# A change to a kernel

A Trainium2 kernel in Tile. Each change is traced through the code before it is run; then its result is given, and at the end why.

## The inputs

From the reference program:

~~~python
D_MODEL = 2048
BATCH = 1
SEQ = 256
DEPTH = 2
CHUNK = 64
Q_BLOCK = 128
N_A = DEPTH // 2
N_B = DEPTH - N_A
RWKV_HEAD = 64
RWKV_HEADS = D_MODEL // RWKV_HEAD
DECAY_LORA = max(32, int(round(1.8 * D_MODEL ** 0.5 / 32)) * 32)
AAA_LORA = max(32, int(round(1.8 * D_MODEL ** 0.5 / 32)) * 32)
GN_EPS = 64e-5
DIFF_HEADS = D_MODEL // 256
DIFF_HEAD_DIM = D_MODEL // DIFF_HEADS // 2
SUBLN_EPS = 1e-5
DEEPNORM_ALPHA = (2.0 * DEPTH) ** 0.25
DEEPNORM_BETA = (8.0 * DEPTH) ** -0.25
LN_EPS = 1e-5
DEPTH_2 = 1
NSA_HEADS = 8
NSA_KV_GROUPS = 2
NSA_HG = NSA_HEADS // NSA_KV_GROUPS
NSA_DK = 128
NSA_WIDTH = NSA_HEADS * NSA_DK
KV_W = NSA_KV_GROUPS * NSA_DK
CMP_BLOCK = 32
CMP_STRIDE = 16
SEL_BLOCK = 64
SEL_TOPN = 16
WINDOW = 512
FORCE = 1e4
NEG = -1e30
RET_HEADS = 4
RET_DK = 256
RET_DV = 256
RET_WIDTH = RET_HEADS * RET_DV
RET_CHUNK = 128
ROPE_BASE = 10000.0
GN_EPS_2 = 1e-6
MIX_WIDTH = NSA_WIDTH + RET_WIDTH
T5_BUCKETS = 32
T5_MAX_DIST = 128
D_FF = 4 * D_MODEL
def setup_inputs(seed=0):
    out = dict(first_inputs(seed))
    for name, value in second_inputs(seed + 1).items():
        if name != "x":
            out[name + "_2"] = value
    return out
def setup_inputs(seed=0):
    import zlib
    import numpy as np
    out = dict(_drawn_inputs(seed))
    spreads = {}
    factors = {'a_mu_lora': 3.639,
     'a_w1': 8.0,
     'a_w2': 8.0,
     'a_k_k': 5.708,
     'a_k_a': 3.93,
     'a_gn_g': 4.117,
     'a_gn_b': 8.0,
     'b_lambda': 8.0,
     'b_subln_g': 5.415,
     'cmp_pe_k_2': 8.0,
     'cmp_b1_k_2': 51.568,
     'cmp_b1_v_2': 8.0}
    for name, (base, spread) in spreads.items():
        noise = np.random.default_rng([zlib.crc32(name.encode()), seed]).standard_normal(out[name].shape)
        drawn = base * np.exp(spread * noise) if base else spread * noise
        out[name] = __import__('jax').numpy.asarray(drawn.astype(out[name].dtype))
    for name, factor in factors.items():
        out[name] = (out[name] * factor).astype(out[name].dtype)
    return out
~~~

## The kernel

This version passes the check below. Parts that the changes do not touch are left out, as marked.

~~~python
import math
from contextlib import ExitStack
import numpy as np
import concourse.bass as bass
import concourse.tile as tile
from concourse import mybir
F32 = mybir.dt.float32
FR = mybir.dt.float32r
AF = mybir.ActivationFunctionType
OP = mybir.AluOpType
AX = mybir.AxisListType.X
PS = bass.MemoryType.PSUM
DRAM = bass.MemoryType.DRAM
D = 2048
T = 256
KT = 16
ALPHA = 4.0 ** 0.25
LN_EPS = 1e-5
GN_EPS = 64e-5
# ... lines 20 to 28 stand in the diff
    c = {}
    p = np.arange(128)
    c["ident"] = np.eye(128, dtype=np.float32)
    same = (p[:, None] // 64) == (p[None, :] // 64)
    incl = same & (p[:, None] <= p[None, :])
# ... lines 34 to 40 stand in the diff
    c["id16"] = np.broadcast_to(np.eye(16, dtype=np.float32).reshape(1, 256), (128, 256))
    k = np.arange(256)
    dist = []
    for tt, hi in ((0, 128), (1, 256)):
        q = tt * 128 + p
        d = np.abs(q[:, None] - k[None, :hi]).astype(np.float64)
        dist.append(np.where(k[None, :hi] // 64 <= q[:, None] // 64, d, 1e32))
    c["dist"] = np.concatenate(dist, 1).astype(np.float32)
    inv = 10000.0 ** (-np.arange(0, 256, 2, dtype=np.float64) / 256)
    inv = inv.astype(np.float32).astype(np.float64)
    ang = (np.arange(256, dtype=np.float64)[:, None] * inv[None, :]).astype(np.float32).astype(np.float64)
    c["cos"] = np.cos(ang).reshape(2, 128, 128).transpose(1, 0, 2).reshape(128, 256).astype(np.float32)
    c["sin"] = np.sin(ang).reshape(2, 128, 128).transpose(1, 0, 2).reshape(128, 256).astype(np.float32)
    dec_r = []
    for h in range(4):
        lg = math.log(1.0 - 2.0 ** (-5.0 - h))
        m, q = p[:, None].astype(np.float64), np.arange(256)[None, :]
        full = np.where(q >= m, np.exp(np.maximum(q - m, 0) * lg), 0.0) / 16.0
        dec_r.append(np.concatenate([full, full[:, :128]], 1))
    c["ret"] = np.concatenate(dec_r, 1).astype(np.float32)
    c["v31"] = (p >= 31).astype(np.float32)[:, None]
    off, parts = {}, []
    n = 0
    for name, a in c.items():
        off[name] = (n, a.shape[1])
        parts.append(a)
        n += a.shape[1]
    pack = np.ascontiguousarray(np.concatenate(parts, 1), dtype=np.float32)
    rel = 255 - np.arange(384)
    nn = np.maximum(rel, 0)
    nf = np.maximum(nn, 1).astype(np.float32)
    large = 16 + (np.log(nf / np.float32(16)) / np.float32(np.log(128 / 16)) * np.float32(16)).astype(np.int32)
    large = np.minimum(large, 31)
    bucket = np.where(nn < 16, nn, large)
    onehot = np.zeros((33, 384), np.float32)
# ... lines 76 to 78 left out
    return pack, off, onehot
_PACK, _OFF, _ONEHOT = const_tables()
def body(tc, I, out, dbg=None, stop=99):
    nc = tc.nc
    V, S, G, PE = nc.vector, nc.scalar, nc.gpsimd, nc.tensor
    dbg = dbg or {}
    with ExitStack() as ctx:
# ... lines 86 to 90 left out
        sm = ctx.enter_context(tc.tile_pool(name="sm", bufs=2))
# ... lines 92 to 94 left out
        def mbank(*dims):
            t = pm.tile([128, 512], F32, tag="m", name="m")
            if dims:
                n = int(np.prod(dims))
                names = "abcd"[:len(dims)]
                return t[:, :n].rearrange(
                    f"p ({' '.join(names)}) -> p {' '.join(names)}", **{k: v for k, v in zip(names, dims)})
            return t
# ... lines 103 to 105 left out
        def const(name, pool=cst, eng=None):
            o, n = _OFF[name]
            t = pool.tile([128, n], F32, tag="c_" + name, name="c_" + name)
            (eng or S).dma_start(t, I["consts"][:, o:o + n])
            return t
        def load(pool, name, src, shape, eng=None, **kw):
            t = pool.tile(shape, F32, tag=name, name=name, **kw)
            (eng or S).dma_start(t, src)
            return t
        def bc_rows(src, n):
            return bass.AP(tensor=src.tensor, offset=src.offset, ap=[[0, 128], [1, n]])
# ... lines 117 to 121 left out
        S.copy(warm, mhalf)
        lnc = cst.tile([128, 15, KT], F32, name="lnc")
        def rpow(dst, src, n):
            G.tensor_tensor(dst, src, mhalf.to_broadcast([128, n]), op=OP.pow)
        def transpose(dst, src, n=128):
            PE.transpose(dst, src, ident[:n, :n])
# ... lines 128 to 134 left out
        def split_from(hlx, g, ks, ts, src):
            h, l = hlx.h[g][:, ks, ts], hlx.l[g][:, ks, ts]
            S.copy(h, src)
            V.tensor_sub(l, src, h.bitcast(F32))
        def tok_to_hl(hlx, g, src, tts=(0, 1)):
            if hlx.h[g] is None:
                hlx.alloc(g)
            for tt in tts:
                p = mbank(4, 128)
                for i in range(4):
                    transpose(p[:, i], src[:, tt, 128 * i:128 * i + 128])
                split_from(hlx, g, slice(0, 4), slice(128 * tt, 128 * tt + 128), p)
# ... lines 147 to 156 left out
        def in_turn(gens):
            live, waiting = [], list(gens)
            while live or waiting:
                if waiting:
                    live.append(waiting.pop(0))
                live = [g for g in live if next(g, "end") is None]
                if live or waiting:
                    yield
# ... lines 165 to 167 left out
        def dense(hlx, w, n=512, ks=None, hook=None):
            acc = [pa.tile([128, 512], F32, tag="acc", name="acc") for _ in range(2)]
            ks = ks or list(range(KT))
            for q in range(0, len(ks), 2):
# ... lines 172 to 174 left out
                for i in range(2):
                    wh = hl.tile([128, 512], FR, tag="wh", name="wh")[:, :n]
                    wl = hl.tile([128, 512], FR, tag="wl", name="wl")[:, :n]
                    S.copy(wh, r[:, i])
                    V.tensor_sub(wl, r[:, i], wh.bitcast(F32))
                    k = ks[q + i]
                    g, kk = divmod(k, 4)
                    first, last = q + i == 0, q + i == len(ks) - 1
                    for tt in range(2):
                        sl = slice(128 * tt, 128 * tt + 128)
                        a, b = hlx.h[g][:, kk, sl], hlx.l[g][:, kk, sl]
                        o = acc[tt][:, :n]
                        PE.matmul(o, a, wh, start=first, stop=False)
                        PE.matmul(o, a, wl, start=False, stop=False)
                        PE.matmul(o, b, wh, start=False, stop=last)
# ... lines 190 to 193 left out
        def norm_between(hlo, w, evac, finish, hlx, src, gain, offset, w_next, wp):
            def tr(g, tt):
                def go(acc):
                    if hlx.h[g] is None:
                        hlx.alloc(g)
                    p = mbank(4, 128)
# ... lines 200 to 202 left out
                    for i in range(4):
                        c = slice(4 * g + i, 4 * g + i + 1)
                        if offset is None:
                            S.activation(y[:, i], p[:, i], AF.Copy, scale=gain[:, c])
                        else:
                            S.activation(y[:, i], p[:, i], AF.Identity, scale=gain[:, c], bias=offset[:, c])
                    split_from(hlx, g, slice(0, 4), slice(128 * tt, 128 * tt + 128), y)
# ... lines 210 to 224 left out
        def residual_ln(res_block, dst):
            stats = sm.tile([128, 2, 4, 6], F32, tag="st", name="st", bufs=1)
# ... lines 227 to 240 left out
        def gain_rows(dst, gain, offset, after=None):
            for j in range(4):
                for tt in range(2):
                    def piece(j=j, tt=tt):
                        d = dst[:, tt, 512 * j:512 * j + 512]
                        E = (G, V)[j % 2]
                        E.tensor_mul(d, d, gain[j])
                        E.tensor_add(d, d, offset[j])
                        if after:
                            after(tt, j)
                    side.append(piece)
# ... lines 252 to 261 left out
        def lag_block(hlx, w, store, hooks, place=0):
            lag = min(LAG, len(store) + 2)
            acc = [pa.tile([128, 512], F32, tag="acc", name="acc") for _ in range(2)]
            parts = {}
            def products(tt, k):
                g, kk = divmod(k, 4)
                sl = slice(128 * tt, 128 * tt + 128)
                a, b = hlx.h[g][:, kk, sl], hlx.l[g][:, kk, sl]
                wh, wl = parts[k]
                PE.matmul(acc[tt], a, wh, start=k == 0, stop=False)
                PE.matmul(acc[tt], a, wl, start=False, stop=False)
                PE.matmul(acc[tt], b, wh, start=False, stop=k == KT - 1)
            for step in range(KT + lag):
# ... lines 275 to 277 left out
                if step < KT:
# ... lines 279 to 288 left out
                    S.copy(wh, raw[:, step % 2])
                    V.tensor_sub(wl, raw[:, step % 2], wh.bitcast(F32))
                    parts[step] = wh, wl
                    products(0, step)
                if step >= lag:
                    products(1, step - lag)
# ... lines 295 to 301 left out
        with ExitStack() as actx:
            ap1 = actx.enter_context(tc.tile_pool(name="ap1", bufs=1))
            ap2 = actx.enter_context(tc.tile_pool(name="ap2", bufs=2))
# ... lines 305 to 307 left out
            for g in range(4):
                if g % 2 == 0:
                    x2g = ap1.tile([128, 2, 4, T], F32, tag=f"AT{g // 2}", name="xg")
                xg.append(x2g[:, g % 2])
# ... lines 312 to 318 left out
            for g in range(4):
                xx = ap2.tile([128, 4, T], F32, tag=("ZR", "KBt")[g // 2], name="xxg", bufs=(3, 2)[g // 2])
                xxg.append(xx)
                E = G if g else V
                for i in range(0, 4, 2):
                    E.tensor_sub(xx[:, i:i + 2, 1:], xg[g][:, i:i + 2, :T - 1], xg[g][:, i:i + 2, 1:])
                    E.tensor_scalar(xx[:, i:i + 2, 0:1], xg[g][:, i:i + 2, 0:1], -1.0, None, op0=OP.mult)
            turns = [0]
            def mix_place():
                turns[0] += 1
                tag = ("ms", "M", "Y", "sig", "Ei")[turns[0] % 5]
                return ap1.tile([128, 2, T], F32, tag=tag, name="ms")
            def mix(dst, x, xx, which, k):
                V.scalar_tensor_tensor(dst, xx, muP[:, which, k:k + 1], x, op0=OP.mult, op1=OP.add)
            def mix_pair(which, q):
                ms = mix_place()
                g, h = divmod(q, 2)
# ... lines 336 to 338 left out
            def mixed(which, ahead=8):
                hx = HL()
                def pair(q):
                    if q % 2 == 0:
                        hx.alloc(q // 2)
                    split_from(hx, q // 2, slice(2 * (q % 2), 2 * (q % 2) + 2), slice(0, T), mix_pair(which, q))
                left = list(range(ahead, 8))
# ... lines 346 to 353 left out
            def mixed_again(which):
                hx = HL()
                for q in range(8):
                    xt = ap2.tile([128, 2, T], F32, tag="k0", name="xt")
                    S.dma_start(xt, I["xT"][:, 2 * q:2 * q + 2])
                    xx = ap1.tile([128, 2, T], F32, tag="xx", name="xx")
# ... lines 360 to 363 left out
                    ms = ap1.tile([128, 2, T], F32, tag="ms", name="ms")
                    for i in range(2):
                        mix(ms[:, i], xt[:, i], xx[:, i], which, 2 * q + i)
                    split_from(hx, q // 2, slice(2 * (q % 2), 2 * (q % 2) + 2), slice(0, T), ms)
# ... lines 368 to 370 left out
            def r_block(j, hook=None):
                acc = dense(hx, I["w_r"][j], hook=hook)
                rT = ap1.tile([128, 4, T], F32, tag="E", name="rT")
                def turn(tt, e):
                    p = mbank(4, 128)
# ... lines 376 to 381 left out
                for tt in range(2):
                    e = ap2.tile([128, 512], F32, tag="k0", name="ev")
                    S.copy(e, acc[tt])
                    soon.append(lambda tt=tt, e=e: turn(tt, e))
            hw = ap1.tile([97, T], F32, name="hw")
            ha = ap1.tile([96, T], F32, name="ha")
            V.memset(hw[96:97], 1.0)
            pt = [mbank(256), mbank(256)]
            def low_rank(q, li):
                w1 = ap1.tile([128, 2, 128], F32, tag="pr", name="lw1")
                S.dma_start(w1, I[("w1", "a1")[li]][:, 2 * q:2 * q + 2])
                wp = ap1.tile([128, 2, 2, 128], FR, tag=("f", "tha")[li], name="lwp")
                S.copy(wp[:, 0], w1)
                V.tensor_sub(wp[:, 1], w1, wp[:, 0].bitcast(F32))
                ms = mix_pair(4 + li, q)
                mh = ap2.tile([128, 2, T], FR, tag="k1", name="mh")
                ml = ap2.tile([128, 2, T], FR, tag="yb", name="ml")
                S.copy(mh, ms)
                V.tensor_sub(ml, ms, mh.bitcast(F32))
                for i in range(2):
                    for n, (a, b) in enumerate(((0, mh), (0, ml), (1, mh))):
                        PE.matmul(pt[li], wp[:, a, i], b[:, i], start=q + i + n == 0, stop=q == 7 and i + n == 3)
            def low_rank_end():
                S.activation(hw[:96], pt[0][:96], AF.Tanh)
                S.copy(ha, pt[1][:96])
# ... lines 407 to 409 left out
            for q in range(8):
                for li in range(2):
                    side.append(lambda q=q, li=li: low_rank(q, li))
                    side.append(lambda: None)
            side.append(low_rank_end)
            for j in range(1, 4):
                r_block(j)
            a0h = ap1.tile([128, KT], F32, name="a0h")
            kah = ap1.tile([128, KT], F32, name="kah")
            kab = ap1.tile([128, KT], F32, name="kab")
# ... lines 420 to 422 left out
            rkm = ap1.tile([128, KT + 24, 2], F32, name="rkm")[:, :KT]
# ... lines 424 to 426 left out
            hx, _ = mixed(1)
            def k_block(j):
                acc = dense(hx, I["w_k"][j])
                kkb = ap1.tile([128, 512], F32, tag="xx", name="kkb")
                S.dma_start(kkb, bc_rows(I["k_k"][512 * j:512 * j + 512], 512))
                kT = ap1.tile([128, 4, T], F32, tag="E", name="kT")
                kkT = ap1.tile([128, 4, T], F32, tag="KB", name="kkT")
                def turn(tt, w, src, dst, cp):
                    p = mbank(4, 128)
# ... lines 436 to 441 left out
                for tt in range(2):
                    k0 = ap2.tile([128, 8, 64], F32, tag="k0", name="k0")
                    k1 = ap2.tile([128, 512], F32, tag="k1", name="k1")
                    k0f = k0.rearrange("p a n -> p (a n)")
                    V.tensor_mul(k0f, acc[tt], kkb)
                    S.copy(k1, acc[tt])
                    sq = ap1.tile([128, 8, 64], F32, tag="sq8", name="sq8")
                    S.activation(sq, k0, AF.Square)
                    ss = sm.tile([128, 8], F32, tag="ss", name="ss")
                    V.reduce_sum(ss, sq, axis=AX)
                    V.tensor_scalar(ss, ss, 1e-24, None, op0=OP.max)
                    rpow(ss, ss, 8)
                    G.tensor_mul(k0, k0, ss[:, :, None].to_broadcast([128, 8, 64]))
                    soon.append(lambda tt=tt, k1=k1: turn(tt, 1, k1, kT, S.copy))
                    later.append(lambda tt=tt, k0f=k0f: turn(tt, 2, k0f, kkT, V.tensor_copy))
                soon.extend(later)
            for j in range(4):
                k_block(j)
            hx, _ = mixed(2)
            vs = []
            def v_block(j, hook):
                acc = dense(hx, I["w_v"][j], hook=hook)
# ... lines 464 to 471 stand in the diff
            S.dma_start(trif, I["consts"][:, _OFF["tri"][0]:_OFF["mask_a"][0]])
            S.copy(tri, trif)
            d2s = [da.tile([2, 16, 4160], F32, name=f"d2_{i}") for i in range(2)]
            zt = ap1.tile([128, 1040], F32, tag="AT0", name="zt")
# ... lines 476 to 481 stand in the diff
                cols = slice(256 * gi, 256 * gi + 256)
                rkl = load(ap2, "rkl", rkd[gi // 2][:, :, u], [128, 3, 2, T], S)
                rj, kg, kkg = rkl[:, 0], rkl[:, 1], rkl[:, 2]
                w2 = load(ap2, "w2", I["w2"][:, :, cols], [97, 2, 256], S)
                zp = mbank(2, 256)
                for tt in range(2):
                    PE.matmul(zp[:, tt], hw[:, 128 * tt:128 * tt + 128], w2[:, 0], start=True, stop=True)
                sl = ap1.tile([128, 2, 256], FR, tag="tha", name="sl")
                sig = ap1.tile([128, 2, 256], F32, name="sig")
                S.activation(sig, zp, AF.Tanh, scale=0.5)
                V.tensor_scalar(sig, sig, 0.5, 0.5, op0=OP.mult, op1=OP.add)
                sh = ap1.tile([128, 2, 256], FR, tag="f", name="sh")
                S.copy(sh, sig)
                V.tensor_sub(sl, sig, sh.bitcast(F32))
                yield 0.9
                E = ap1.tile([128, 2, 2, 2, 128], F32, tag="E", name="E")
                Ei = ap1.tile([128, 2, 2, 128], F32, tag="Ei", name="Ei")
                dec = math.exp(-0.5)
                for ct in range(2):
                    ep = mbank(2, 2, 128)
                    for tt in range(2):
                        for i, part in enumerate((sh, sl)):
                            PE.matmul(ep[:, tt], part[:, tt, 128 * ct:128 * ct + 128], tri, start=i == 0, stop=i == 1)
                    S.activation(E[:, ct], ep, AF.Exp, scale=-dec)
                    S.activation(Ei[:, ct], ep[:, :, 0], AF.Exp, scale=dec)
                PC = sm.tile([128, 2, 4], F32, tag="PC", name="PC", bufs=4)
                V.tensor_copy(PC.rearrange("p c (t e) -> p c t e", t=2), E[:, :, :, 0, 63::64])
                yield 0.9
                zp = mbank(2, 256)
                tha = ap1.tile([128, 2, 256], F32, tag="tha", name="tha")
                f = ap1.tile([128, 2, 256], F32, tag="f", name="f")
                for ct in range(2):
                    PE.matmul(zp[:, ct], w2[:96, 1, 128 * ct:128 * ct + 128], ha, start=True, stop=True)
                for ct in range(2):
                    c = c0 + ct
                    S.activation(tha[:, ct], zp[:, ct], AF.Tanh, bias=a0h[:, c:c + 1], scale=0.5)
                    V.tensor_scalar(f[:, ct], tha[:, ct], kah[:, c:c + 1], kab[:, c:c + 1],
                                    op0=OP.mult, op1=OP.add)
                yield 0.9
                KB = ap1.tile([128, 2, 2, 4, 64], F32, tag="KB", name="KB")
                ZR = ap2.tile([128, 2, 2, 4, 64], F32, tag="ZR", name="ZR", bufs=3)
                q4 = lambda t: t.rearrange("p c t (e n) -> p (c t) e n", e=2)
                KBs = KB.rearrange("p c t s n -> p (c t) s n")
                ZRs = ZR.rearrange("p c t s n -> p (c t) s n")
                c4 = lambda t: t.rearrange("p c (t e n) -> p (c t) e n", t=2, e=2)
                kp = f
                V.tensor_mul(kp, kg, f)
                V.tensor_mul(KBs[:, :, 0::3], c4(kp), q4(Ei))
                ba = tha
                V.scalar_tensor_tensor(ba, tha, 1.0, kkg, op0=OP.add, op1=OP.mult)
# ... lines 532 to 552 stand in the diff
                        PE.matmul(bp[:, tt, 2 * ct:2 * ct + 2], rj[:, ct, 128 * tt:128 * tt + 128],
                                  rkm[:, 2 * gi + ct], start=True, stop=True)
                bon = sm.tile([128, 2, 4], F32, tag="bon", name="bon", bufs=4)
                V.tensor_copy(bon, bp)
                d1 = dr.tile([16, 4160], F32, tag="d1", name="d1")
                ATe = AT.rearrange("p a (t e) n -> p (a t) e n", e=2)
# ... lines 559 to 565 stand in the diff
                blk = [[1040, 64], [64, 16], [1, 16]]
                nc.sync.dma_start(A16, bass.AP(tensor=d1.tensor, offset=d1.offset, ap=blk))
                G.tensor_copy(X16[:, 0].rearrange("p a b -> p (a b)"), id16)
                for s in range(15):
                    n, w = 15 - s, s + 1
                    G.tensor_mul(pr[:, :n, :w], A16[:, s, s + 1:, None].to_broadcast([64, n, w]),
                                 X16[:, 0, s:s + 1, :w].to_broadcast([64, n, w]))
                    G.tensor_add(X16[:, 0, s + 1:, :w], X16[:, 0, s + 1:, :w], pr[:, :n, :w])
                G.tensor_copy(X16[:, 1], X16[:, 0].rearrange("p a b -> p b a"))
                d2 = d2s[gi % 2]
                for v in range(2):
                    G.dma_start(bass.AP(tensor=d2.tensor, offset=d2.offset + v * 66560, ap=blk), X16[:, v])
                W["p", gi] = dict(KB=KB, ZR=ZR, AT=AT, ATe=ATe, PC=PC, bon=bon, d2=d2)
                yield 0.1
            def wkv_products(gi, W, KB, ZR, AT, ATe, PC, bon, d2):
                KBt = ap2.tile([128, 2, 4, 128], F32, tag="KBt", name="KBt")
                for ct in range(2):
                    p = mbank(4, 128)
                    for i in range(4):
# ... lines 585 to 590 stand in the diff
                    nc.sync.dma_start(xd[B].rearrange("p v m t -> p (v m) t"),
                                bass.AP(tensor=d2.tensor, offset=d2.offset + 4160 * eo,
                                        ap=[[64, 64], [8320, 16], [1, 64]]))
                if gi == 0:
# ... lines 595 to 656 stand in the diff
                        for ct in range(2):
                            PE.matmul(sp[:, ct], KBt[:, ct, ci], VU[:, tt, eo, 2 * ct:2 * ct + 2],
                                      start=True, stop=True)
                        Sn = ap2.tile([128, 2, 128], F32, tag="St", name="St")
                        src = sp
                        if ci:
                            V.tensor_add(Sn, sp, St)
                            src = Sn
# ... lines 665 to 689 stand in the diff
                V.tensor_add(y8, y8, st[:, 0, :, None].to_broadcast([128, 8, 64]))
                V.tensor_scalar(st[:, 1], st[:, 1], 1.0 / 64, GN_EPS, op0=OP.mult, op1=OP.add)
                rpow(st[:, 1], st[:, 1], 8)
                E.tensor_mul(y8, y8, st[:, 1, :, None].to_broadcast([128, 8, 64]))
                gn = ap2.tile([128, 2, 256], F32, tag="k1", name="gn")
                G.dma_start(gn, bass.AP(tensor=I["gn"].tensor, offset=I["gn"].offset + 256 * gi,
                                        ap=[[0, 128], [D, 2], [1, 256]]))
                y2 = yb.rearrange("p t a n -> p t (a n)")
                E.tensor_mul(y2, y2, gn[:, 0:1].to_broadcast([128, 2, 256]))
                E.tensor_add(y2, y2, gn[:, 1:2].to_broadcast([128, 2, 256]))
                for tt in range(2):
                    V.tensor_mul(vg[:, tt], vg[:, tt], bon[:, tt, :, None].to_broadcast([128, 4, 64]))
                E.tensor_add(vo[:, :, cols], vo[:, :, cols], y2)
                yield 0.1
            def g_block(j, hook=None, before=None):
                acc = dense(hx, I["w_g"][j], hook=hook)
                before()
                for tt in range(2):
                    th = ap2.tile([128, 512], F32, tag="k0", name="th")
                    S.activation(th, acc[tt], AF.Tanh, scale=0.5)
                    V.scalar_tensor_tensor(th, th, 1.0, acc[tt], op0=OP.add, op1=OP.mult)
                    o = vo[:, tt, 512 * j:512 * j + 512]
                    V.scalar_tensor_tensor(o, o, 0.5, th, op0=OP.mult, op1=OP.mult)
            W = {}
            def begin(gi):
                return wkv_prepare(gi, W)
            def products(gi):
                yield from wkv_products(gi, W, **W.pop(("p", gi)))
            def run(gi):
                while len(vs) <= gi // 2:
                    yield None
                yield from wkv_run(gi, W, **W.pop(gi))
            def finish(gi):
                yield from wkv_finish(gi, **W.pop(("f", gi)))
                W["done"] = gi
# ... lines 725 to 730 stand in the diff
                    m = min(live, key=lambda x: (x[0], x[1]))
                    try:
                        w = next(m[2])
                        m[0] += (w or 0) / m[3]
                        yield w
                    except StopIteration:
                        live.remove(m)
# ... lines 738 to 751 stand in the diff
                yield from finish(7)
            steps = program()
            state = dict(spent=0.0, given=0.0)
            def step():
                try:
                    w = next(steps)
                    state["spent"] = max(state["spent"], state["given"]) if w is None else state["spent"] + w
                    return True
                except StopIteration:
                    return False
            def hook():
                state["given"] += PLAN / (8 * KT)
                while state["spent"] < state["given"] and step():
                    pass
            for j in range(4):
                v_block(j, hook)
            hx = mixed_again(3)
            def done_to(gi):
                while W.get("done", -1) < gi:
# ... lines 771 to 782 left out
        with tc.tile_pool(name="lna", bufs=2) as wp:
            def res_a(tt, j):
                xr = load(wp, "xr", I["x"][128 * tt:128 * tt + 128, 512 * j:512 * j + 512], [128, 512], G, bufs=4)
# ... lines 786 to 791 left out
        def silu_gate(o, acc, wp, scale=None, half=0.5):
            th = wp.tile([128, 512], F32, tag="th", name="th")
            S.activation(th, acc, AF.Tanh, scale=half)
            if scale is not None:
                z = wp.tile([128, 512], F32, tag="gz", name="gz")
                S.activation(z, acc, AF.Copy, scale=scale)
# ... lines 798 to 800 left out
        def block_T(dst, acc, wp, scale=None):
            def turn(tt, e):
                p = mbank(4, 128)
# ... lines 804 to 806 left out
            for tt in range(2):
                e = wp.tile([128, 512], F32, tag="ev", name="ev")
                if scale is None:
                    S.copy(e, acc[tt])
                else:
                    S.activation(e, acc[tt], AF.Copy, scale=scale[:, tt:tt + 1])
                soon.append(lambda tt=tt, e=e: turn(tt, e))
        x2 = x1
        hx2 = HL()
        yp_ = ctx.enter_context(tc.tile_pool(name="yp", bufs=1))
        with ExitStack() as bctx:
# ... lines 818 to 820 left out
            lamp = load(b1, "lamp", bc_rows(I["lam"], 512), [128, 512], G)
# ... lines 822 to 824 left out
            V.reduce_sum(lm[:, 0:2], lv[:, :, 0], axis=AX)
# ... lines 826 to 829 left out
            sub = load(b1, "sub", bc_rows(I["subln"], 256), [128, 256], G)
# ... lines 831 to 839 left out
            for j in range(4):
                acc = dense(hx1, I["w_vb"][j])
                for tt in range(2):
                    S.copy(vt[:, tt, 512 * j:512 * j + 512], acc[tt])
# ... lines 844 to 846 left out
            def diff_head(h, qT):
# ... lines 848 to 851 left out
                for tt in range(2):
                    nk = 128 * (tt + 1)
                    p = mbank(2, nk)
                    for m in range(2):
                        PE.matmul(p[:, m], qT[:, 2 * (h % 2) + m, 128 * tt:128 * tt + 128], kT[:, 2 * h + m, :nk],
                                  start=True, stop=True)
                    sb = b2.tile([128, 2, 256], F32, tag="sb", name="sb", bufs=4)[:, :, :nk]
                    V.scalar_tensor_tensor(sb, p, scale,
                                           bias[:, None, 128 * tt:128 * tt + nk].to_broadcast([128, 2, nk]),
                                           op0=OP.mult, op1=OP.add)
                    mx = sm.tile([128, 4], F32, tag="mx", name="mx")
                    sums = sm.tile([128, 2], F32, tag="sums", name="sums")
                    V.reduce_max(mx[:, 0:2], sb, axis=AX)
                    V.tensor_scalar(mx[:, 0:2], mx[:, 0:2], -1.0, None, op0=OP.mult)
                    for m in range(2):
                        S.activation(sb[:, m], sb[:, m], AF.Exp, bias=mx[:, m:m + 1], accum_out=sums[:, m:m + 1])
# ... lines 868 to 871 left out
                    sbs.append(sb)
                yield
                yield
                for tt in range(2):
                    pT = mbank(2, 128)
# ... lines 877 to 880 left out
                    aTs.append(aT)
                yield
                for tt in range(2):
                    o = mbank(256)
                    for k in range(tt + 1):
                        PE.matmul(o, aTs[tt][:, k], vt[:, k, 256 * h:256 * h + 256], start=k == 0, stop=k == tt)
                    oe = b2.tile([128, 256], F32, tag="oe", name="oe")
                    junk = b2.tile([128, 256], F32, tag="junk", name="junk")
                    S.copy(oe, o)
                    S.activation(junk, o, AF.Square, accum_out=ss[:, tt:tt + 1])
                    ops.append(oe)
# ... lines 892 to 896 left out
            for j in range(4):
# ... lines 898 to 900 left out
                for h in (2 * j, 2 * j + 1):
                    heads.append(diff_head(h, qT))
                side.append(stepped(in_turn(heads)))
            hob = HL()
            for j in range(4):
# ... lines 906 to 910 left out
                soon.append(lambda j=j: tok_to_hl(hob, j, ob[:, :, 512 * j:512 * j + 512]))
# ... lines 912 to 914 left out
        def rms_stats(parts, n=2):
            r = sm.tile([128, n], F32, tag=f"rms{n}", name="rms")
            V.reduce_sum(r, parts, axis=AX)
# ... lines 918 to 920 left out
        def square_part(src, tt, j, parts, wp):
            junk = wp.tile([128, 512], F32, tag="ev", name="jk")
            S.activation(junk, src[:, tt, 512 * j:512 * j + 512], AF.Square, accum_out=parts[:, tt, j:j + 1])
        ssC = cst.tile([128, 3, 2, 4], F32, name="ssC")
        with tc.tile_pool(name="lnb", bufs=2) as wp:
# ... lines 926 to 934 left out
        with ExitStack() as cctx:
# ... lines 936 to 945 left out
            oneh = load(c1, "oneh", I["onehot"], [33, 384], G)
# ... lines 947 to 950 left out
            def t5_table():
                p = mbank(384)
                PE.matmul(p[:8], t5t, oneh, start=True, stop=True)
                V.tensor_copy(t5s, p[:8])
                G.dma_start(t5d, t5s)
                G.dma_start(t5r, bass.AP(tensor=t5d.tensor, offset=t5d.offset, ap=[[0, 128], [384, 8], [1, 384]]))
                G.dma_start(T5, bass.AP(tensor=t5r.tensor, offset=t5r.offset + 127,
                                        ap=[[8 * 384 - 1, 128], [384, 8], [1, 256]]))
            G.dma_start(v31, I["consts"][:, _OFF["v31"][0]:_OFF["v31"][0] + 1])
# ... lines 960 to 963 left out
            cw2 = load(c1, "cw2", I["cmp_w2"], [128, 2, 128], G)
# ... lines 965 to 983 left out
            def compress(kv):
                hp = mbank(2, 15)
                def fetch(i):
                    nc.sync.dma_start(cw1[:, i % 2], I["cmp_w1"][kv, :, 4 * i:4 * i + 4])
                def piece(i):
                    if i == 0:
                        for ver in range(2):
                            V.tensor_add(cAB[:, ver].rearrange("p g (n l) -> p g n l", l=16),
                                         cT[:, 2 * kv:2 * kv + 2].rearrange("p g (n l) -> p g n l", l=16),
                                         peT[:, kv, None, None, 16 * ver:16 * ver + 16].to_broadcast([128, 2, 16, 16]))
# ... lines 994 to 997 left out
                    for l in range(4 * i, 4 * i + 4):
                        ver, lo = divmod(l, 16)
                        src = cAB[:, ver].rearrange("p g (n l) -> p g n l", l=16)
                        PE.matmul(hp, cw1[:, i % 2, l % 4], src[:, :, ver:ver + 15, lo], start=l == 0, stop=l == 31)
# ... lines 1002 to 1012 left out
                def finish():
                    if kv == 0:
                        p = mbank(2, 15)
                        PE.matmul(p, cw2[:, 0], z[:, 2], start=True, stop=True)
                        V.tensor_copy(kcT[:, :, :15], p)
                    else:
                        p = mbank(2, 128)
                        for g in range(2):
                            PE.matmul(p[:15, g], z[:, 2, g], cw2[:, 1], start=True, stop=True)
# ... lines 1022 to 1025 left out
            def gate_products():
                whl = c1.tile([128, 2 * KT, 2, 32], FR, tag="rt0", name="whl")[:, :KT]
                S.copy(whl[:, :, 0], wg)
                V.tensor_sub(whl[:, :, 1], wg, whl[:, :, 0].bitcast(F32))
                p = mbank(256)
                for k in range(KT):
                    g, kk = divmod(k, 4)
                    PE.matmul(p[:64], whl[:, k], hx2.h[g][:, kk], start=k == 0, stop=k == KT - 1,
                              skip_group_check=True)
                    PE.matmul(p[:32], whl[:, k, 0], hx2.l[g][:, kk], start=False, stop=k == KT - 1,
                              skip_group_check=True)
                S.copy(gT, p[:64])
            def gate_finish():
                for tt in range(2):
                    p = mbank(64)
# ... lines 1041 to 1049 left out
            for i in range(2):
                acc = dense(hx2, I["w_in0"][3 + i])
                for tt in range(2):
                    e = c2.tile([128, 512], F32, tag="ev", name="ev")
                    S.activation(e[:, :256], acc[tt][:, :256], AF.Copy, scale=rs2[:, tt:tt + 1])
                    S.activation(vcat[:, i, tt], acc[tt][:, 256:], AF.Copy, scale=rs2[:, tt:tt + 1])
                    def turn_k(i=i, tt=tt, e=e):
                        p = mbank(2, 128)
# ... lines 1058 to 1060 left out
                    soon.append(turn_k)
# ... lines 1062 to 1143 left out
            def ret_head(h):
# ... lines 1145 to 1158 left out
                st = sm.tile([128, 2, 6], F32, tag="rst", name="rst")
# ... lines 1160 to 1195 left out
        with tc.tile_pool(name="d1", bufs=1) as d1, tc.tile_pool(name="d2", bufs=2) as d2:
# ... lines 1197 to 1216 left out
        with ExitStack() as mctx:
# ... lines 1218 to 1221 left out
            def up(qd):
# ... lines 1223 to 1323 left out
~~~

## The check

Each version is built for the chip and then run in the instruction-level simulator with its race detector on. The run must end, and the outputs must be finite and agree with the reference within bounds. A version can fail by a data race, a semaphore race, a deadlock, NaN or inf, wrong values, a read of memory that it has not written, or a refusal by the build. The simulator fills memory that was never written with NaN and refuses most reads of bytes that still belong to an earlier tile. Tile gives a tile its slot at its first write; tiles of one tag take their slots in the order in which the code first writes them, while other ready work may be reordered; a deadlock over slots is found when the kernel is built. The race detector takes semaphore waits and drains, with what follows from them, as order. Queue order serves between TensorE's matmuls and transposes, except in the row-tile case below; on another engine it does not order a compute instruction's write after an earlier compute instruction's read, whatever the distance. It also counts as data races, when nothing orders them, two engines on one PSUM bank and 32-partition quadrant, reads included; two matmuls from different row tiles of one tiling mode into one bank and quadrant; and two Pool instructions in which different Q7 cores both read or both write the same 16 partitions, the cores being counted from each operand's start partition. A wait on an engine's compute instruction covers its earlier compute instructions. Most reads of SBUF or PSUM bytes last written under another tensor's name are refused, padding included.

## Change 1, to the kernel above

~~~diff
--- before.py
+++ after.py
@@ -20,9 +20,9 @@
 RMS_EPS = 1e-6
 LAM_INIT = 0.8 - 0.6 * math.exp(-0.3)
 MASKED = -1e30
-PLAN = 203.0
-SP = ((0.0, 0.2), (0.2, 0.8), (0.6, 0.8))
-PAUSE = 8.0
+PLAN = 230.0
+SP = ((0.35, 0.55), (0.2, 0.8), (0.6, 0.8))
+SLOW = 4.0
 AHEAD = 2
 LAG = 10
 def const_tables():
@@ -34,7 +34,7 @@
     excl = same & (p[:, None] < p[None, :])
     c["tri"] = np.concatenate([incl, excl], 1).astype(np.float32)
     s, t = p[:, None] % 64, np.arange(64)[None, :]
-    c["mask_a"] = np.concatenate([s < t, s <= t], 1).astype(np.float32)
+    c["mask_a"] = np.concatenate([s <= t, s < t, s <= t], 1).astype(np.float32)
     r = p[:, None] % 64
     c["off"] = (r // 16 > t // 16).astype(np.float32)
     c["bdiag"] = same.astype(np.float32)
@@ -464,8 +464,10 @@
                 for tt in range(2):
                     S.copy(vo[:, tt, 512 * j:512 * j + 512], acc[tt])
                 vs.append(j)
-            tables = load(ap1, "tables", I["consts"][:, _OFF["mask_a"][0]:_OFF["id16"][0]], [128, 320])
-            mask_a, off, bdiag = tables[:, 0:128], tables[:, 128:192], tables[:, 192:320]
+            tables = load(ap1, "tables", I["consts"][:, _OFF["mask_a"][0]:_OFF["id16"][0]], [128, 384])
+            off, bdiag = tables[:, 192:256], tables[:, 256:384]
+            mask_a = bass.AP(tensor=tables.tensor, offset=tables.offset,
+                             ap=[list(tables.ap[0]), [0, 2], [64, 2], [1, 128]])
             id16 = load(ap1, "id16", I["consts"][0:64, _OFF["id16"][0]:_OFF["id16"][0] + 256], [64, 256])
             tri = ap1.tile([128, 256], FR, name="tri")
             trif = ap1.tile([128, 256], F32, tag="pr", name="trif")
@@ -476,6 +478,7 @@
             G.memset(zt, 0.0)
             for d2 in d2s:
                 G.dma_start(bass.AP(tensor=d2.tensor, offset=d2.offset, ap=[[1040, 128], [1, 1040]]), zt)
+            zc, rc = (slice(64, 128), slice(0, 64)), (slice(0, 64), slice(64, 128))
             def wkv_prepare(gi, W):
                 c0 = 2 * gi
                 u = slice(2 * (gi % 2), 2 * (gi % 2) + 2)
@@ -532,21 +535,25 @@
                 V.scalar_tensor_tensor(KBs[:, :, 1:3].rearrange("p a s n -> p a (s n)"),
                                        ba.rearrange("p c (t n) -> p (c t) n", t=2), -0.5,
                                        Ei.rearrange("p c t n -> p (c t) n"), op0=OP.mult, op1=OP.mult)
-                V.tensor_mul(ZRs[:, :, 0::2], c4(kkg), q4(E[:, :, :, 1]))
-                V.tensor_mul(ZRs[:, :, 1::2], c4(rj), q4(E[:, :, :, 0]))
+                V.tensor_mul(ZRs[:, :, 1:3].rearrange("p a s n -> p a (s n)"),
+                             kkg.rearrange("p c (t n) -> p (c t) n", t=2),
+                             E[:, :, :, 1].rearrange("p c t n -> p (c t) n"))
+                V.tensor_mul(ZRs[:, :, 0::3], c4(rj), q4(E[:, :, :, 0]))
                 V.tensor_mul(rj, rj, kp)
                 yield 0.1
                 AT = ap1.tile([128, 4, 4, 128], F32, tag=f"AT{gi % 3}", name="AT")
-                for ch in range(4):
-                    ct, h = divmod(ch, 2)
-                    hb = slice(64 * h, 64 * h + 64)
-                    p = mbank(4, 128)
+                for ct in range(2):
+                    ps = [mbank(4, 128) for _ in range(2)]
                     for ci in range(4):
                         tt, eo = divmod(ci, 2)
-                        PE.matmul(p[:, ci], KB[hb, ct, tt, 2 * eo:2 * eo + 2], ZR[hb, ct, tt, 2 * eo:2 * eo + 2],
-                                  start=True, stop=True)
-                    V.tensor_mul(AT[:, ch], p, mask_a[:, None, :].to_broadcast([128, 4, 128]))
-                    yield 0.9
+                        for h in range(2):
+                            hb = slice(64 * h, 64 * h + 64)
+                            PE.matmul(ps[h][:, ci], KB[hb, ct, tt, 2 * eo:2 * eo + 2],
+                                      ZR[hb, ct, tt, 2 * eo:2 * eo + 2], start=True, stop=True)
+                    for h in range(2):
+                        V.tensor_mul(AT[:, 2 * ct + h].rearrange("p (t e) n -> p t e n", e=2),
+                                     ps[h].rearrange("p (t e) n -> p t e n", e=2), mask_a)
+                    yield 1.2
                 bp = mbank(2, 4)
                 for tt in range(2):
                     for ct in range(2):
@@ -559,7 +566,7 @@
                 for eo in range(2):
                     B = slice(64 * (1 - eo), 64 * (1 - eo) + 64)
                     nc.sync.dma_start(bass.AP(tensor=d1.tensor, offset=d1.offset + 4160 * eo,
-                                              ap=[[64, 64], [8320, 8], [1, 64]]), ATe[B, :, eo, 0:64])
+                                              ap=[[64, 64], [8320, 8], [1, 64]]), ATe[B, :, eo, zc[eo]])
                 A16 = ap1.tile([64, 16, 16], F32, tag="A16", name="A16")
                 X16 = ap1.tile([64, 2, 16, 16], F32, tag="X16", name="X16")
                 pr = ap1.tile([64, 16, 16], F32, tag="pr", name="pr")
@@ -585,6 +592,15 @@
                         transpose(p[:, i], KB[:, ct, i // 2, 2 * (i % 2):2 * (i % 2) + 2])
                     S.copy(KBt[:, ct], p)
                 yield 0.9
+                Zt = ap1.tile([128, 2, 2, 128], F32, tag="Zt", name="Zt")
+                for ct in range(2):
+                    p = mbank(4, 128)
+                    for i in range(4):
+                        transpose(p[:, i], ZR[:, ct, i // 2, 2 * (i % 2):2 * (i % 2) + 2])
+                    for eo in range(2):
+                        B = slice(64 * (1 - eo), 64 * (1 - eo) + 64)
+                        (S.copy, V.tensor_copy)[eo](Zt[B, ct], p[B, eo::2])
+                yield 0.9
                 xd = ap1.tile([128, 2, 8, 64], F32, tag="xd", name="xd")
                 for eo in range(2):
                     B = slice(64 * (1 - eo), 64 * (1 - eo) + 64)
@@ -595,62 +611,71 @@
                     dump("AT", AT)
                     dump("KBt", KBt)
                     dump("ZR", ZR)
-                W[gi] = dict(AT=AT, ATe=ATe, ZR=ZR, KBt=KBt, PC=PC, bon=bon, xd=xd)
+                W[gi] = dict(AT=AT, ATe=ATe, ZR=ZR, KBt=KBt, PC=PC, bon=bon, xd=xd, Zt=Zt)
                 yield 0.1
-            def wkv_run(gi, W, AT, ATe, ZR, KBt, PC, bon, xd):
+            def wkv_run(gi, W, AT, ATe, ZR, KBt, PC, bon, xd, Zt):
                 cols = slice(256 * gi, 256 * gi + 256)
                 X, XT = xd[:, 0], xd[:, 1]
+                Bs = [slice(64, 128), slice(0, 64)]
+                Ks = [slice(0, 64), slice(64, 128)]
                 def mm8(lhs, rhs):
                     p = mbank(8, 64)
                     for m in range(8):
                         for eo in range(2):
-                            B = slice(64 * (1 - eo), 64 * (1 - eo) + 64)
+                            B = Bs[eo]
                             PE.matmul(p[B, m], lhs(m, eo, B), rhs(m, eo, B), start=True, stop=True)
                     return p
                 of = lambda t: (lambda m, eo, B: t[B, m])
                 M = ap1.tile([128, 8, 64], F32, tag="M", name="M")
                 Y = ap1.tile([128, 8, 64], F32, tag="Y", name="Y")
-                XT2 = ap2.tile([128, 8, 64], F32, tag="XT2", name="XT2")
-                p = mm8(lambda m, eo, B: ATe[B, m, eo, 0:64], of(X))
+                XT2 = ap1.tile([128, 8, 64], F32, tag="XT2", name="XT2")
+                p = mm8(lambda m, eo, B: ATe[B, m, eo, zc[eo]], of(X))
                 V.tensor_mul(M, p, off[:, None, :].to_broadcast([128, 8, 64]))
-                yield 1.3
+                yield 1.1
                 prev = XT
                 for dst in (XT2, Y, XT2):
                     p = mm8(of(M), of(prev))
                     V.tensor_add(dst, p, XT)
                     prev = dst
-                    yield 1.3
+                    yield 1.1
                 if gi == 0:
                     dump("XT2", XT2)
                 VU = ap1.tile([128, 2, 2, 4, 64], F32, tag="VU", name="VU")
                 vg = vo[:, :, cols].rearrange("p t (a n) -> p t a n", a=4)
                 S.copy(VU[0:64, :, 0], vg[0:64])
                 S.copy(VU[64:128, :, 1], vg[64:128])
+                AV = ap1.tile([128, 8, 64], F32, tag="Y", name="AV")
+                p = mm8(lambda m, eo, B: AT[Ks[eo], m // 2, 2 * (m % 2) + eo, zc[eo]],
+                        lambda m, eo, B: vg[Ks[eo], m % 2, m // 2])
+                S.copy(AV, p)
+                yield 1.1
+                p = mbank(2, 2, 2, 64)
+                for ct in range(2):
+                    for tt in range(2):
+                        for eo, h in ((0, 0), (1, 1), (0, 1), (1, 0)):
+                            hb = slice(64 * h, 64 * h + 64)
+                            PE.matmul(p[hb, ct, tt, eo], Zt[Bs[eo], ct, tt, hb], XT2[Bs[eo], 4 * ct + 2 * h + tt],
+                                      start=True, stop=True)
+                for ct in range(2):
+                    V.tensor_copy(ZR[:, ct, :, 1:3], p[:, ct])
+                yield 0.9
+                p = mm8(of(XT2), of(AV))
+                for eo in range(2):
+                    S.copy(VU[Bs[eo], :, eo], p[Bs[eo]].rearrange("p (a t) n -> p t a n", t=2))
+                yield 1.1
                 yb = ap2.tile([128, 2, 4, 64], F32, tag="yb", name="yb")
                 st = sm.tile([128, 4, 8], F32, tag="gst", name="gst")
                 St = None
                 for ci in range(4):
                     tt, eo = divmod(ci, 2)
-                    B = slice(64 * (1 - eo), 64 * (1 - eo) + 64)
-                    K = slice(64 * eo, 64 * eo + 64)
-                    qp = mbank(4, 64)
-                    for ch in range(4):
-                        PE.matmul(qp[B, ch], AT[K, ch, ci, 0:64], vg[K, tt, ch], start=ch == 0,
-                                  stop=ch == 3 and ci == 0, skip_group_check=True)
+                    B, K = Bs[eo], Ks[eo]
+                    zp = mbank(4, 64)
                     if ci:
                         for ct in range(2):
-                            PE.matmul(qp[B, 2 * ct:2 * ct + 2], ZR[:, ct, tt, 2 * eo], St[:, ct],
-                                      start=False, stop=ct == 1, skip_group_check=True)
-                    Q = ap2.tile([128, 4, 64], F32, tag="Q", name="Q")
-                    S.copy(Q[B], qp[B])
-                    yield 0.7
-                    up = mbank(4, 64)
-                    for ch in range(4):
-                        PE.matmul(up[B, ch], XT2[B, 2 * ch + tt], Q[B, ch], start=True, stop=True)
-                    S.copy(VU[B, tt, eo], up[B])
-                    yield 0.4
-                    if eo == 0:
-                        yp = mbank(4, 64)
+                            PE.matmul(zp[:, 2 * ct:2 * ct + 2], ZR[:, ct, tt, 2 * eo:2 * eo + 2], St[:, ct],
+                                      start=ct == 0, stop=False, skip_group_check=True)
+                        V.tensor_add(VU[B, tt, eo], zp[B], VU[B, tt, eo])
+                        yield 0.6
                     Sn = None
                     if ci < 3:
                         sp = mbank(2, 128)
@@ -665,25 +690,19 @@
                         for ct in range(2):
                             V.scalar_tensor_tensor(Sn[:, ct], src[:, ct], PC[:, ct, ci:ci + 1], bdiag,
                                                    op0=OP.mult, op1=OP.mult)
-                        yield 0.4
-                    for ct in range(2):
-                        if ci:
-                            PE.matmul(yp[K, 2 * ct:2 * ct + 2], ZR[:, ct, tt, 2 * eo + 1], St[:, ct],
-                                      start=ct == 0, stop=False, skip_group_check=True)
-                        for ch in (2 * ct, 2 * ct + 1):
-                            PE.matmul(yp[K, ch], AT[:, ch, ci, 64:128], VU[:, tt, eo, ch],
-                                      start=ci == 0 and ch == 0, stop=ch == 3, skip_group_check=True)
+                    for ch in range(4):
+                        PE.matmul(zp[K, ch], AT[:, ch, ci, rc[eo]], VU[:, tt, eo, ch],
+                                  start=ci == 0 and ch == 0, stop=ch == 3, skip_group_check=True)
+                    S.copy(yb[K, tt], zp[K])
                     St = Sn
-                    if eo == 1:
-                        for ch in range(4):
-                            S.activation(yb[:, tt, ch], yp[:, ch], AF.Copy, accum_out=st[:, 0, 4 * tt + ch:4 * tt + ch + 1])
-                    yield 0.7
+                    yield 1.1
                 W["f", gi] = dict(yb=yb, st=st, bon=bon, vg=vg)
             def wkv_finish(gi, yb, st, bon, vg):
                 cols = slice(256 * gi, 256 * gi + 256)
                 E = V if gi == 7 else G
                 y8 = yb.rearrange("p t a n -> p (t a) n")
                 sq = ap1.tile([128, 8, 64], F32, tag="sq8", name="sq8")
+                V.reduce_sum(st[:, 0], y8, axis=AX)
                 V.tensor_scalar(st[:, 0], st[:, 0], -1.0 / 64, None, op0=OP.mult)
                 for i in range(8):
                     S.activation(sq[:, i], y8[:, i], AF.Square, bias=st[:, 0, i:i + 1], accum_out=st[:, 1, i:i + 1])
@@ -725,6 +744,9 @@
             def chain(*gs):
                 for g in gs:
                     yield from g
+            def slow(g, by):
+                for w in g:
+                    yield w and w * by
             def merge(*gs):
                 live = [[a, i, g, t / (b - a)] for i, (g, t, a, b) in enumerate(gs)]
                 while live:
@@ -738,14 +760,14 @@
             def program():
                 while soon or side:
                     yield None
-                yield from chain(begin(0), products(0), begin(1))
-                yield PAUSE
+                yield from slow(begin(0), SLOW)
+                yield from slow(merge((products(0), 1.9, 0.0, 1.0), (begin(1), 6.3, 0.0, 0.9)), SLOW)
                 for gi in range(8):
-                    gs = [(run(gi), 13.6, 0.0, 1.0)]
+                    gs = [(run(gi), 13.7, 0.0, 1.0)]
                     if gi + 1 < 8:
-                        gs.append((products(gi + 1), 1.0, *SP[0]))
+                        gs.append((products(gi + 1), 1.9, *SP[0]))
                     if gi + 2 < 8:
-                        gs.append((begin(gi + 2), 6.5, *SP[1]))
+                        gs.append((begin(gi + 2), 6.3, *SP[1]))
                     if gi:
                         gs.append((finish(gi - 1), 0.1, *SP[2]))
                     yield from merge(*gs)
~~~

### Trace

1. Hunks in order.
- Constants: `PLAN`, `SP`, `SLOW` change pacing only; `PAUSE` is removed.
- `mask_a` table grows to 192 columns: `s <= t`, `s < t`, `s <= t`.
- `tables` becomes [128, 384]; `off` 192:256, `bdiag` 256:384; `mask_a` is a hand-built AP.
- `zc`, `rc`: column halves per `eo`.
- `ZR` slot order becomes r, z, z, r; `AT` is built from two `mbank` tiles per `ct`.
- The `d1` store reads `zc[eo]`.
- New SBUF tile `Zt` (tag "Zt", `ap1`), evacuated from one bank by `S.copy` and `V.tensor_copy`.
- `wkv_run`: `XT2` moves to `ap1`; new `AV` (tag "Y"); a new product overwrites `ZR[:, ct, :, 1:3]`; `VU` is seeded; `zp` replaces `qp`, `up`, `yp`.
- `wkv_finish` gains `V.reduce_sum(st[:, 0], y8)`.
- `slow`, and a new `program` prologue.

2. Mask. The AP `[[0, 2], [64, 2], [1, 128]]` gives `eo`=0 columns 0:128 (inclusive, strict) and `eo`=1 columns 64:192 (strict, inclusive). `ZR` slots 0:2 are (r, z) and slots 2:4 are (z, r). So z is at 64:128 for `eo`=0 and 0:64 for `eo`=1, which equals `zc`, and it gets the strict mask. The highest column is 191, inside the 384-column row. The load covers 192+64+128 = 384 columns. Mask and layout agree.

3. `AT` products. `h`=0 reads partitions 0:64 into `ps[0]`, `h`=1 reads 64:128 into `ps[1]`. Each row tile has its own tile and therefore its own bank. No shared bank arises.

4. `Zt`. Transposing slots `2*(i%2):+2` puts z on partitions 64:128 for even `i` and 0:64 for odd `i`. `p[B, eo::2]` with `B`=64:128 takes `i`=0,2; with 0:64 takes `i`=1,3. ScalarE touches quadrants 2,3 and VectorE quadrants 0,1 of the bank. The Trainium skill, page "PSUM — Partial Sum Buffer", states that different quadrants of one bank may be accessed together. Both halves and both `ct` are written before `wkv_run` reads `Zt`. `Zt` takes 2048 bytes a partition; tag "Q" (2 × 1024) and one `XT2` slot (2048) go away, so space shrinks.

5. `mm8` as it stood. Operands on `B`, output on `B`: rows 64:128 write quadrants 2,3, rows 0:64 write quadrants 0,1. Two row tiles never share a quadrant. For `AV` the operands are on `Ks[eo]` and the output on `Bs[eo]`: rows 0:64 write quadrants 2,3, rows 64:128 write 0,1. Still one row tile per quadrant. Index check: `m` = 2·ch + tt, `AT[.., m // 2, 2*(m % 2) + eo]` is chunk `ci`, `vg[.., m % 2, m // 2]` is (tt, ch). The removed code used `XT2[B, 2 * ch + tt]`, the same order. `AV` takes tag "Y" after the last read of `Y` in the third `mm8(of(M), of(prev))`, which comes earlier in the code.

6. The new `ZR` product. All matmuls write the one tile `p = mbank(2, 2, 2, 64)`, 512 floats, one bank. Operand rows are `Bs[eo]`, output partitions are `hb`. First trip, `ct`=0, `tt`=0:
- (eo 0, h 0): rows 64:128, output partitions 0:64, columns 0:64.
- (eo 1, h 1): rows 0:64, output 64:128, columns 64:128.
- (eo 0, h 1): rows 64:128, output 64:128, columns 0:64.
- (eo 1, h 0): rows 0:64, output 0:64, columns 64:128.
All are 64 × 64 tiles, one tiling mode. Do two row tiles write one bank and quadrant? Quadrants 2,3 are written by the second matmul from rows 0:64 and directly afterwards by the third from rows 64:128. Quadrants 0,1 are written by the first from rows 64:128 and the fourth from rows 0:64. The next trip, `tt`=1, opens with rows 64:128 into partitions 0:64 right after the fourth. The third trip (`ct`=1, `tt`=0, columns 256:384) and the last (columns 384:512) repeat this in the same bank.

7. What orders them? They are TensorE instructions with disjoint columns and no instruction of another engine between them; the only reader, `V.tensor_copy(ZR[:, ct, :, 1:3], p[:, ct])`, follows all sixteen. Their inputs `Zt` and `XT2` are complete before the first, so no input wait falls between them that covers an earlier matmul of this loop. Tile gives two TensorE instructions queue order, and the check rejects queue order across row tiles. The Trainium skill, page "PSUM — Partial Sum Buffer", states that different row tiles of one tiling mode cannot write one bank and quadrant together, and its rule is to guard PSUM by bank × quadrant, not by address. The pairing order in the tuple only separates alternate neighbours; the second and third matmul remain adjacent on quadrants 2,3. This is a data race on every schedule, first at `gi`=0.

8. Values of that product. Columns of `p[:, ct]` are (tt, eo, 64), and `ZR` slots 1:3 are z for `eo`=0 and `eo`=1. The index `4*ct + 2*h + tt` equals 2·ch + tt. The write over `ZR` follows the transposes and `AT` matmuls, which Tile tracks. The algebra is consistent.

9. `VU`. `p[Bs[eo]]` viewed as (t, a, n) fills `VU[Bs[eo], :, eo]`; the `vg` copies fill the `Ks[eo]` halves. Every element has a writer.

10. `zp` flags. At `ci`=0 the first `zp[K, 0]` matmul has `start`, clearing the bits of quadrants 0,1; `ch`=1..3 overwrite. At `ci`=1, `ct`=0 starts over all four quadrants, `ct`=1 overwrites columns 128:256, and the `AT` matmuls add on `K`=64:128. Slots 2:4 are (z, r), so r·S lies on 64:128 = `K` and z·S on `B`. At `ci`=2 the halves swap, matching slots 0:2. At `ci`=3 as at 1. `V.tensor_add` reads `zp[B]`, the matmuls write `zp[K]`, and those matmuls read the `VU` it writes. `S.copy(yb[K, tt], zp[K])` fills both halves over `eo`. The accumulation is sound.

11. `st[:, 0]` lost its `accum_out` writer; the added `reduce_sum` writes it before the scale. `slow` passes `None` through. `Zt` has one slot: `products(gi + 1)` starts at 0.35 of the merge; the reader in `run(gi)` is emitted after 5.5 of 13.7 (0.40). The `Zt` write comes after the first `yield 0.9`, at 0.35 + 0.9/9.5 = 0.445, when `run` is past 0.40. The reader is emitted first, so the slot frees. `mix_place` also uses tag "Y"; the call order with `mixed(2)` puts it before the program, and line 771 onward is left out.

12. Weighing. No refusal or slot cycle follows from the printed lines; the slot order of `Zt` closes narrowly. The row-tile conflict of steps 6 and 7 is certain in `run(0)`. The forecast is a data race on the PSUM bank of the `ZR` product.

Verdict before the run: it fails with a data race (chance of passing: 12 in 100).

### Result

The version failed with a data race.

~~~text
PsumBankConflict: PSUM bank conflict (core 0): PE WRITE(m_3188) and the earlier PE WRITE(m_3188) both use PSUM bank 7, partitions 64-95, and nothing orders them: the earlier instruction is PE instruction #1388 and engine PE is only synchronized with PE instructions through #1370. PSUM collision: two Tensor Engine matmuls from different row tiles (stationary operands at SBUF partitions 0 and 64, tiling mode 64x64) write the same PSUM bank quadrant (partitions 64-127 and 64-127) without ordering. The PE array runs different row tiles of one tiling mode concurrently; on trn2 this is NRT error 1004 (PSUM_COLLISION) at 4 or more fp32 columns per matmul and silently wrong sums at 1-2 columns.
Prior Instruction I-3190 :  PE Matmult out=[dt.float32@m_3188_set+32832:[[512, 64], [1, 64]]] in=[dt.float32@XT2_2983_set+128:[[512, 64], [1, 64]], dt.float32@Zt_2845_set+64:[[512, 64], [1, 64]]] start_tensor_calc=True stop_tensor_calc=True tile_size=(64, 64) tile_position=(0, 64) 
Current Instruction I-3191 :  PE Matmult out=[dt.float32@m_3188_set+32768:[[512, 64], [1, 64]]] in=[dt.float32@XT2_2983_set+32896:[[512, 64], [1, 64]], dt.float32@Zt_2845_set+32832:[[512, 64], [1, 64]]] start_tensor_calc=True stop_tensor_calc=True tile_size=(64, 64) tile_position=(64, 64) 
~~~

## Trying a fix

Steps 6 and 7 found this fault. I-3190, rows 0, is the (1, 1) matmul; I-3191, rows 64, is (0, 1). Both write m_3188, bank 7, partitions 64-127. Give each `eo` its own bank, and let `hb` fix the output partitions for `ZR` as now.

~~~diff
--- before.py
+++ after.py
@@ -650,13 +650,13 @@
                 S.copy(AV, p)
                 yield 1.1
-                p = mbank(2, 2, 2, 64)
+                ps = [mbank(2, 2, 64) for _ in range(2)]
                 for ct in range(2):
                     for tt in range(2):
                         for eo, h in ((0, 0), (1, 1), (0, 1), (1, 0)):
                             hb = slice(64 * h, 64 * h + 64)
-                            PE.matmul(p[hb, ct, tt, eo], Zt[Bs[eo], ct, tt, hb], XT2[Bs[eo], 4 * ct + 2 * h + tt],
+                            PE.matmul(ps[eo][hb, ct, tt], Zt[Bs[eo], ct, tt, hb], XT2[Bs[eo], 4 * ct + 2 * h + tt],
                                       start=True, stop=True)
-                for ct in range(2):
-                    V.tensor_copy(ZR[:, ct, :, 1:3], p[:, ct])
+                for eo in range(2):
+                    V.tensor_copy(ZR[:, :, :, 1 + eo], ps[eo])
                 yield 0.9
                 p = mm8(of(XT2), of(AV))
~~~

`ps[0]` receives only rows 64:128 and `ps[1]` only rows 0:64, so no bank sees two row tiles. The two copies fill slots 1 and 2 for every `ct` and `tt`, as before. Two "m" tiles are open at once, as already in the `AT` loop, and no `yield` falls between them. A slot cycle is unlikely; the larger risk is a fault in the later `zp` loop or the accuracy of the result, which the race hid. Chance of passing: 84 in 100.

The patched version passed the check.

The run confirms that the two tiles remove the conflict and that the later `zp` loop and the values pass; the patched version was not run on a chip. The patch cures the fault: in this product each bank now has one row tile, so the two row tiles need no order between them. It uses one more "m" tile during this product and gives up no part of the change. The printed lines show no second place to mend.

## Why change 1 failed

The rule stands in the message and in the Trainium skill, page "PSUM — Partial Sum Buffer": two TensorE writes from different row tiles of one tiling mode into one bank and quadrant, with nothing to order them, can collide, with error 1004 at four or more fp32 columns. These write 64, so a chip is exposed to the fault too (not run). Before the change, the 64-row matmuls into `up` and into each `p` of the `AT` loop came from one row tile per tile, and `mm8` kept each row tile to its own quadrants.

The trace in hindsight. The forecast was right, by the real cause. Steps 6 and 7 decided it, and they hold.

Step 11 has one statement that the printed lines support only in part, "the call order with `mixed(2)` puts it before the program": `left = list(range(ahead, 8))` with `ahead=8` and the use of `mix_place` rest partly on left-out lines, but `hx, _ = mixed(2)` is printed before the `v_block(j, hook)` loop that steps the program, and neither run contradicts the statement. The narrow `Zt` slot order is settled: the failing version was built, and the patched version, with the same `yield` values, passed. Its words "line 771 onward is left out" are too wide: only lines 771 to 782 are left out there, and printed lines follow. The trace named no second fault, and none showed.

To carry over. When a change packs 64-row matmuls into one PSUM tile, list operand start partition and output partitions for each matmul. If two row tiles of one tiling mode reach the same quadrant of one bank, give each row tile its own PSUM tile or its own quadrants, or put a wait that orders them between the matmuls; disjoint columns or another issue order alone do not separate them.
